# Convolution and gated-recurrence trunk with layer norms and routed mixture of experts

A Trainium2 kernel in raw Bass, and a series of changes to it. Each change is traced through the code, then its result is given.

Each engine runs its own hand-written program, and counted semaphores with `wait_ge` are the only order between engines. The trunk multiplies high and low halves of weights and activations into PSUM. ACT writes each high part, DVE the remainder, and PE adds three products per step. After the output projection, DVE applies the residual and the first layer norm, PE transposes the rows and computes router logits, and DVE derives two slots in `dest` for each token. GpSimd scatters rows into `xs`, and all engines then step through 16 expert blocks, plus up to seven overflow blocks counted in `plan`. SP streams the expert weights into `est`, ACT and DVE split them into `ehi` and `elo`, and the block outputs go to `ys`, from which rows are gathered, combined and normalised.

## The inputs

The reference program's inputs, by name, type and shape:

~~~text
x: float32 [1, 512, 1024]
w_in: float32 [1, 1024, 7680]
conv_a_w: float32 [1, 3, 1024]
w_branch_a: float32 [1, 1024, 1024]
conv_r_w: float32 [1, 4, 1280]
conv_r_b: float32 [1, 1280]
w_rg_a: float32 [1, 10, 128, 128]
b_rg_a: float32 [1, 10, 128]
w_rg_x: float32 [1, 10, 128, 128]
b_rg_x: float32 [1, 10, 128]
rg_lambda: float32 [1, 1280]
w_branch_r: float32 [1, 1280, 1024]
w_out: float32 [1, 1024, 1024]
ln1_g: float32 [1, 1024]
ln1_b: float32 [1, 1024]
w_router: float32 [1024, 16]
b_router: float32 [16]
w_exp_gate: float32 [1, 16, 1024, 512]
w_exp_up: float32 [1, 16, 1024, 512]
w_exp_down: float32 [1, 16, 512, 1024]
ln2_g: float32 [1, 1024]
ln2_b: float32 [1, 1024]
~~~

## The kernel

This version passes the check below. Parts that the changes do not touch are left out, as marked.

~~~python
from contextlib import ExitStack
import concourse.bass as bass
from concourse import mybir
P = 128
F32 = mybir.dt.float32
F32R = mybir.dt.float32r
BF16 = mybir.dt.bfloat16
I32 = mybir.dt.int32
U32 = mybir.dt.uint32
ACT = mybir.ActivationFunctionType
ALU = mybir.AluOpType
AX = mybir.AxisListType.X
ds = bass.ds
KIB = 1024
LN_EPS = 1e-5
GELU_A = 0.044715
GELU_S = 2.0 * 0.7978845608028654
class Chain:
    def __init__(self, eng, sem):
        self.eng, self.sem, self.n = eng, sem, 0
    def link(self, ins):
        ins.then_inc(self.sem, 1)
        self.n = self.n + 1
        self.eng.wait_ge(self.sem, self.n)
    def loop(self, trips, body, per):
        start = self.n
        with self.eng.Fori(0, trips) as i:
            self.n = i * per + start
            body(i)
        self.n = start + trips * per
def trunk_moe(nc, x, w_in, conv_a_w, w_branch_a, conv_r_w, conv_r_b, w_rg_a, b_rg_a, w_rg_x, b_rg_x,
              rg_lambda, w_branch_r, w_out, ln1_g, ln1_b, w_router, b_router,
              w_exp_gate, w_exp_up, w_exp_down, ln2_g, ln2_b, out):
    _, S, D = x.shape
    DR = conv_r_b.shape[1]
    NE, DF = w_exp_gate.shape[1], w_exp_gate.shape[3]
    GRP = 4
    NG = NE // GRP
    KD, KR, KF = D // P, DR // P, DF // P
    TT = S // P
    ALPHA = 2.0 ** 0.25
    BLOCKS = NE + (2 * S - 1) // (P + 1)
    ZEROS = 16 * (2 * BLOCKS - NE)
    assert (S, D, DR, NE, DF) == (512, 1024, 1280, 16, 512)
    COL_H, COL_B, COL_C = 0, D, 2 * D
    COL_XR, COL_YR = 3 * D, 3 * D + DR
    COL_GA, COL_GR = 3 * D + 2 * DR, 4 * D + 2 * DR
    N_XR = 0
    N_A = N_XR + KR
    N_BA = N_A + 3 * KD
    N_YR = N_BA + KD
    N_GA = N_YR + KR
    N_GR = N_GA + KD
    N_BR = N_GR + KD
    N_O = N_BR + KD
    HALVES = 2
    N_END = N_O + HALVES * KD
    SH = S // HALVES
# ... lines 59 to 64 left out
    xs = nc.dram_tensor("xs", (BLOCKS * P, D), F32, kind="Internal").ap()
    ys = nc.dram_tensor("ys", (BLOCKS * P, D), F32, kind="Internal").ap()
    with ExitStack() as ctx:
        base = (nc.sbuf_base + 31) // 32 * 32
        def at(name, kib, shape, dt=F32):
            return nc.alloc_sbuf_tensor_at(name, shape, dt, offset=base + int(kib * KIB))
        def sem(name):
            return ctx.enter_context(nc.semaphore(name))
# ... lines 73 to 108 left out
        iota_e = at("iota_e", 204.9375, [P, NE])
        stat = at("stat", 206, [P, 48])
        gates = at("gates", 205.125, [P, 2, TT])
        dest = at("dest", 205.1875, [P, 2, TT], U32)
        ones_b = at("ones_b", 205.5, [P, P], BF16)
        before_b = at("before_b", 205.75, [P, P], BF16)
        slots = at("slots", 206.25, [P, P])
        alpha_i = at("alpha_i", 206.75, [P, P])
        plan = at("plan", 205.25, [P, 8], I32)
        r16 = [at(f"r16_{i}", 154 + 0.25 * i, [P, TT, NE]) for i in range(20)]
        r4 = [at(f"r4_{i}", 159.5 + 0.0625 * i, [P, TT, NG]) for i in range(8)]
        r1 = [at(f"r1_{i}", 160 + 0.015625 * 2 * i, [P, TT]) for i in range(16)]
        sel = at("sel", 161, [P, TT, NE], BF16)
        r6 = at("r6", 161.25, [P, TT, NG, 6])
        onehot = at("onehot", 155.25, [P, 2, TT, NE])
        chosen = at("chosen", 155.75, [P, 2, TT, NE])
        rowsum = at("rowsum", 161.75, [P, 2, TT])
        x1T = at("x1T", 138, [P, TT, KD, P])
        ln1_gb = at("ln1_gb", 96, [P, 2, D])
        est = [at(f"est{s}", 8 * s, [P, 4, DF]) for s in range(6)]
        ehi = [at(f"ehi{s}", o, [P, 4, DF], F32R) for s, o in enumerate([48, 56, 64, 72, 108, 170])]
# ... lines 130 to 142 left out
        pairs = [ctx.enter_context(nc.psum_tensor(f"ps{n}", [P, 2, S], F32)) for n in "CDAB"]
# ... lines 144 to 243 left out
        C_CA = lambda k, j: k * KD + j
        C_CR = lambda k, j: 3 * KD + k * KR + j
        C_CB = 3 * KD + 4 * KR
        C_BA, C_BX, C_LAM = C_CB + KR, C_CB + 2 * KR, C_CB + 3 * KR
        NROW = C_LAM + KR
        block = ctx.enter_context(nc.Block())
        def load_expert(sp, b, s, expert=None, again=False):
            if again or b > 0:
                if s < 4:
                    sp.wait_ge(gu_lo, b * 4 + (s - 3))
                else:
                    sp.wait_ge(d_lo, b * 2 + (s - 5))
            if expert is not None:
                sp.wait_ge(gu_lo, 4 * NE)
            e = b if expert is None else expert
            w = (w_exp_gate, w_exp_up, w_exp_down)[s // 2]
            w = w[0, e] if isinstance(e, int) else w[0, ds(e, 1)].rearrange("a k n -> (a k) n")
            if s < 4:
                src = w.rearrange("(k p) n -> p k n", p=P)[:, 4 * (s % 2):4 * (s % 2) + 4, :]
            else:
                src = w.rearrange("(k p) n -> p k n", p=P)[:, :, (s - 4) * DF:(s - 3) * DF]
            sp.dma_start(est[s][:], src).then_inc(e_landed[s], 16)
        @block.sync
        def _(sp):
            for t in range(TT):
                sp.dma_start(x1[:, t, :], x2[t * P:(t + 1) * P, :]).then_inc(x_landed[t], 16)
            def load(N, p, src, K=KD):
                if not (isinstance(N, int) and N < 2):
                    sp.wait_ge(w_lo, N - 1)
                    sp.sem_inc(sp_step, 1)
                sp.dma_start(wst[p][:, 0:K, :], src).then_inc(w_landed[p], 16)
            def part(view, c0, j):
                if isinstance(j, int):
                    return view[:, :, c0 + j * P:c0 + (j + 1) * P]
                return view[:, :, ds(j * P + c0, P)]
            def load_rg(j, p):
                if not (isinstance(j, int) and j < 2):
                    sp.wait_ge(rgw_lo, j - 1)
                wa = w_rg_a[0, j] if isinstance(j, int) else w_rg_a[0, ds(j, 1)].rearrange("a i o -> (a i) o")
                wx = w_rg_x[0, j] if isinstance(j, int) else w_rg_x[0, ds(j, 1)].rearrange("a i o -> (a i) o")
                sp.dma_start(rg_st[p][:, 0, :], wa).then_inc(rg_landed[p], 16)
                sp.dma_start(rg_st[p][:, 1, :], wx).then_inc(rg_landed[p], 16)
            load(0, 0, part(win_v, COL_XR, 0))
            r = 0
            for src, n in ((conv_a_w[0].rearrange("k (j c) -> (k j) c", c=P), 3 * KD),
# ... lines 289 to 291 left out
                           (rg_lambda[0].rearrange("(j c) -> j c", c=P), KR)):
                sp.dma_start(rows[r:r + n, :], src).then_inc(rows_landed, 16)
                r += n
            load(1, 1, part(win_v, COL_XR, 1))
# ... lines 296 to 318 left out
            for n in range(HALVES * KD):
# ... lines 320 to 323 left out
                if n == 3:
                    sp.wait_ge(mf_done, KD)
                    for q, v in enumerate((ln1_g, ln1_b)):
                        sp.dma_start(ln1_gb[:, q, :], v.to_broadcast([P, D])).then_inc(ln1_landed, 16)
                if n in (6, 8, 10):
                    load_expert(sp, 0, n // 2)
            for s in range(6):
                load_expert(sp, 1, s)
            for s in range(4):
                load_expert(sp, 2, s)
            with sp.Fori(3, NE) as b:
                for s in range(4):
                    load_expert(sp, b, s, again=True)
                for s in (4, 5):
                    load_expert(sp, b - 1, s, again=True)
            for s in (4, 5):
                load_expert(sp, NE - 1, s)
            sp.wait_ge(plan_done, 1)
            more = sp.value_load(plan[0:1, 7:8], min_val=0, max_val=BLOCKS - NE)
            with sp.If(more > 0):
                with sp.Fori(0, more) as i:
                    e = sp.value_load(plan[0:1, ds(i, 1)], min_val=0, max_val=NE - 1)
                    for s in range(6):
                        load_expert(sp, i + NE, s, expert=e, again=True)
            for n, v in enumerate((ln2_g, ln2_b)):
                sp.dma_start(ln2_gb[:, n, :], v.to_broadcast([P, D])).then_inc(ln2_landed, 16)
            for t in range(TT):
# ... lines 351 to 354 left out
        def _(pool):
# ... lines 356 to 359 left out
            nc.gpsimd.iota(slots[:], pattern=[[1, P]], base=0, channel_multiplier=0,
                           allow_small_or_imprecise_dtypes=True).then_inc(pool_step, 1)
            pool.wait_ge(pool_step, 4)
            nc.gpsimd.affine_select(out=ident[:], in_=ones[:], compare_op=ALU.is_equal, fill=0.0,
                                    base=0, pattern=[[-1, P]], channel_multiplier=1).then_inc(masks, 1)
            nc.gpsimd.affine_select(out=before[:], in_=ones[:], compare_op=ALU.is_gt, fill=0.0,
                                    base=0, pattern=[[1, P]], channel_multiplier=-1).then_inc(masks, 1)
            pool.wait_ge(masks, 2)
            nc.gpsimd.tensor_copy(before_b[:], before[:]).then_inc(masks, 1)
            nc.gpsimd.tensor_copy(ones_b[:], ones[:]).then_inc(masks, 1)
            with pool.Fori(0, BLOCKS) as b:
                pool.wait_ge(tile_done, b + 1)
                pool.dma_start(xs[ds(b * P, P), :], zero[:]).then_inc(zero_done, 16)
            with pool.Fori(NE, BLOCKS) as b:
                pool.wait_ge(tile_done, b + (BLOCKS - NE + 1))
                pool.dma_start(ys[ds(b * P, P), :], zero[:]).then_inc(zero_done, 16)
            pool.wait_ge(zero_done, ZEROS)
            pool.wait_ge(dest_done, 1)
            for t in range(TT):
                for n in range(2):
                    pool.indirect_dma_start(
                        out=xs, out_offset=bass.IndirectOffsetOnAxis(ap=dest[:, n, t:t + 1], axis=0),
                        in_=x1[:, t, :], in_offset=None).then_inc(scat, 16)
            pool.wait_ge(scat, 16 * 2 * TT)
            def load_rows(b, first=False):
                if not first:
                    pool.wait_ge(xe_t, b)
                    pool.wait_ge(xe_t, 2)
                src = xs[b * P:(b + 1) * P, :] if isinstance(b, int) else xs[ds(b * P, P), :]
                pool.dma_start(xe[:], src).then_inc(xe_landed, 16)
            load_rows(1, first=True)
            with pool.Fori(2, NE) as b:
                load_rows(b)
            pool.wait_ge(plan_done, 1)
            more = pool.value_load(plan[0:1, 7:8], min_val=0, max_val=BLOCKS - NE)
            with pool.If(more > 0):
                with pool.Fori(0, more) as i:
                    load_rows(i + NE)
            pool.wait_ge(all_stored, 1)
            for t in range(TT):
                for n in range(2):
                    pool.indirect_dma_start(
                        out=yg[:, n, t, :], out_offset=None, in_=ys,
                        in_offset=bass.IndirectOffsetOnAxis(ap=dest[:, n, t:t + 1], axis=0)
                    ).then_inc(got[t], 16)
        @block.tensor
        def _(pe):
# ... lines 407 to 414 left out
            pe.wait_ge(xt_lo, TT)
            pe.transpose(psB[0][:, 0:NROW], rows[0:NROW, :], ident[0:NROW, 0:NROW]).then_inc(chan_t, 1)
            def product(bank, stat, moving, K, ready=None):
                (s_hi, s_lo), (m_hi, m_lo) = stat, moving
                for k in range(K):
                    if ready is not None:
                        pe.wait_ge(ready, k + 1)
                    pe.matmul(bank, s_hi[:, k, :], m_hi[:, k, :], start=(k == 0), stop=False)
                    pe.matmul(bank, s_hi[:, k, :], m_lo[:, k, :], start=False, stop=False)
                    mm = pe.matmul(bank, s_lo[:, k, :], m_hi[:, k, :], start=False, stop=(k == K - 1))
                return mm
            def tile(N, p, bank, moving, K=KD, ready=None):
                pe.wait_ge(w_lo, N + 1)
                product(bank, (whi[p], wlo[p]), moving, K, ready).then_inc(tile_done, 1)
            def xr(j, p, first=False):
                if not first:
                    pe.wait_ge(xc_done, j - 1)
                tile(j, p, psA[p], (xT_hi, xT_lo))
# ... lines 433 to 485 left out
            def back(t):
                if t >= 2:
                    pe.wait_ge(res_done, t - 1)
                for k in range(KD):
                    mm = pe.transpose(psC[t % 2][:, k // 4, (k % 4) * P:(k % 4 + 1) * P],
                                      yT[:, k, t * P:(t + 1) * P], ident[:])
                mm.then_inc(y_t, 1)
            def x1_back(t):
                pe.wait_ge(x1_done, t + 1)
                if t == 1:
                    pe.wait_ge(x1T_done, 1)
                for k in range(KD):
                    mm = pe.transpose(back_ps[t][:, k // 4, (k % 4) * P:(k % 4 + 1) * P],
                                      x1[:, t, k * P:(k + 1) * P], ident[:])
                mm.then_inc(x1_t, 1)
            def warm(n, bank=psB[1]):
                for _ in range(n):
                    pe.matmul(bank, ehi[0][:, 0, 0:P], ehi[0][:, 0, :], start=True, stop=True)
            def router(t):
                pe.wait_ge(x1T_done, t + 1)
                for k in range(KD):
                    mm = pe.matmul(psB[0][:, t * NE:(t + 1) * NE], x1T[:, t, k, :], wr[:, k, :],
                                   start=(k == 0), stop=(k == KD - 1))
                mm.then_inc(logit_done, 1)
            pe.wait_ge(gr_read, KD)
            pe.wait_ge(small_landed, 32)
            for h in range(HALVES):
                half = [buf[:, :, h * SH:(h + 1) * SH] for buf in (mg_hi, mg_lo)]
                for j in range(KD):
                    n = h * KD + j
                    if n >= 2:
                        pe.wait_ge(yT_done, n - 1)
                    tile(N_O + n, n % 2, psB[n % 2][:, 0:SH], half, ready=mg_l if n == 0 else None)
                    if n == KD:
                        pe.wait_ge(yT_done, KD)
                        back(0)
                        back(1)
            pe.wait_ge(yT_done, HALVES * KD)
            back(2)
            back(3)
            pe.wait_ge(gu_hi, 1)
            x1_back(0)
            warm(5)
            router(0)
            warm(3)
            x1_back(1)
            warm(5)
            router(1)
            warm(12)
            x1_back(2)
            warm(3)
            x1_back(3)
            router(2)
            warm(2)
            router(3)
            warm(30)
            pe.wait_ge(sel_done, 1)
            pe.wait_ge(masks, 4)
            for t in range(TT):
                for q in range(t):
                    pe.matmul(psB[1][:, t * NE:(t + 1) * NE], ones_b[:], sel[:, q, :],
                              start=(q == 0), stop=False)
                pe.matmul(psB[1][:, t * NE:(t + 1) * NE], before_b[:], sel[:, t, :], start=(t == 0), stop=True)
            for q in range(TT):
                mm = pe.matmul(psB[1][:, TT * NE:(TT + 1) * NE], ones_b[:], sel[:, q, :],
                               start=(q == 0), stop=(q == TT - 1))
            mm.then_inc(pos_done, 1)
            def rows_t(b):
                pe.wait_ge(xe_landed, b * 16)
                pe.wait_ge(xe_l, b)
                for k in range(KD):
                    mm = pe.transpose(psC[0][:, k // 4, (k % 4) * P:(k % 4 + 1) * P],
                                      xe[:, k * P:(k + 1) * P], ident[:])
                mm.then_inc(xe_t, 1)
            def gate_up(b, first=False):
                pe.wait_ge(xe_l, b + 1)
                for s in range(4):
                    if s % 2 == 0 and not first:
# ... lines 564 to 572 left out
            def hidden_t(b, first=False):
                pe.wait_ge(h_done, b + 1)
                if not first:
                    pe.wait_ge(h_l, b)
                for k in range(KF):
                    mm = pe.transpose(psC[1][:, 0, k * P:(k + 1) * P], hb[:, k * P:(k + 1) * P], ident[:])
                mm.then_inc(h_t, 1)
            def down(b, first=False):
                pe.wait_ge(h_l, b + 1)
                for s in range(2):
                    if not first:
                        pe.wait_ge(y_evac, b * 2 + (s - 1))
                    pe.wait_ge(d_lo, b * 2 + (s + 1))
                    for k in range(KF):
                        pe.matmul(psB[s], hT_hi[:, k, :], ehi[4 + s][:, k, :], start=(k == 0), stop=False)
                        pe.matmul(psB[s], hT_hi[:, k, :], elo[4 + s][:, k, :], start=False, stop=False)
                        mm = pe.matmul(psB[s], hT_lo[:, k, :], ehi[4 + s][:, k, :], start=False,
                                       stop=(k == KF - 1))
                    mm.then_inc(d_used, 1)
            warm(8, psB[0])
            pe.wait_ge(block0_done, 1)
            for k in range(KD):
                for t in range(TT):
                    mm = pe.matmul(psC[0][:, k // 4, (k % 4) * P:(k % 4 + 1) * P],
                                   x1[:, t, k * P:(k + 1) * P], block0[:, t, :],
                                   start=(t == 0), stop=(t == TT - 1))
            mm.then_inc(xe_t, 1)
            gate_up(0, first=True)
            rows_t(1)
# ... lines 602 to 606 left out
            with pe.Fori(2, NE - 1) as b:
                gate_up(b)
                rows_t(b + 1)
                down(b - 1)
                hidden_t(b)
            gate_up(NE - 1)
            down(NE - 2)
            hidden_t(NE - 1)
            down(NE - 1)
            pe.wait_ge(plan_done, 1)
            more = pe.value_load(plan[0:1, 7:8], min_val=0, max_val=BLOCKS - NE)
            with pe.If(more > 0):
                with pe.Fori(0, more) as i:
                    rows_t(i + NE)
                    gate_up(i + NE)
                    hidden_t(i + NE)
                    down(i + NE)
            pe.wait_ge(diag_done, 1)
            for t in range(TT):
# ... lines 626 to 637 left out
        def _(act):
            A = nc.scalar.activation
            def hi(N, p, K=KD, first=False):
                n, half = N
                act.wait_ge(w_landed[p], half * 16 + 16)
                if not first:
                    act.wait_ge(tile_done, n - 1)
                A(whi[p][:, 0:K, :], wst[p][:, 0:K, :], ACT.Copy).then_inc(w_hi, 1)
# ... lines 646 to 656 left out
            def conv_start(j, p, first=False):
                act.wait_ge(tile_done, j + 1)
                if not first:
                    act.wait_ge(ix_done, j - 1)
                A(xc[p][:], psA[p], ACT.Identity, bias=_col(chan, C_CB, j),
                  scale=_col(chan, C_CR(3, 0), j)).then_inc(xc_start, 1)
            def rg_round(j, p, first=False):
                j, half = j
                act.wait_ge(rg_landed[p], half * 32 + 32)
                if not first:
                    act.wait_ge(rg_done, j - 1)
                A(rg_hi[p][:], rg_st[p][:], ACT.Copy).then_inc(rgw_hi, 1)
            def xc_round(j, p, first=False):
                act.wait_ge(xc_done, j + 1)
                if not first:
                    act.wait_ge(rg_done, j)
                A(xc_hi[:], xc[p][:], ACT.Copy).then_inc(xc_h, 1)
            def sigmoids(j, p, first=False):
                act.wait_ge(rg_done, j + 1)
                if not first:
                    act.wait_ge(ix_done, j - 1)
                A(_tile(zbuf, j), psB[0], ACT.Sigmoid, bias=_col(chan, C_BA, j))
                A(ig[p][:], psB[1], ACT.Sigmoid, bias=_col(chan, C_BX, j)).then_inc(gate_done, 1)
            rg_round((0, 0), 0, first=True)
            rg_round((1, 0), 1, first=True)
# ... lines 682 to 696 left out
            QC = KR * S // 4
# ... lines 698 to 700 left out
            with act.Fori(0, KD // 2) as i:
                for q in range(2):
                    j, m = 2 * i + q, 3 * q
                    N = lambda n: (6 * i + (N_A + m + n), 3 * i + (N_A + m + n) // 2)
# ... lines 705 to 712 left out
                    if q == 0:
                        A(tf[:, ds(i * QC, QC)], zf[:, ds(i * QC, QC)], ACT.Tanh, scale=-0.5)
                        A(zf[:, ds(i * QC, QC)], zf[:, ds(i * QC, QC)], ACT.Exp).then_inc(a_done, 1)
                    hi(N(4), m % 2)
                    act.wait_ge(u_done, j + 1)
                    A(_tile(u_hi, j), tmp[3][:], ACT.Copy).then_inc(u_h, 1)
            act.wait_ge(zero_done, ZEROS)
            with act.Fori(0, KD // 2) as i:
                for p in range(2):
# ... lines 722 to 724 left out
                    if p == 0:
                        act.wait_ge(a_done, i + 1)
                        A(tf[:, ds(i * QC, QC)], tf[:, ds(i * QC, QC)], ACT.Sqrt).then_inc(sq_done, 1)
            act.wait_ge(bt_done, 4)
            with act.Fori(0, KR // 2) as i:
                for p in range(2):
                    j = 2 * i + p
                    act.wait_ge(tile_done, 2 * i + (N_YR + p + 1))
                    act.wait_ge(hg_done, 2 * i)
                    A(yr[p][:], psB[p], ACT.Copy).then_inc(y_sq, 1)
                    hi((2 * i + (N_YR + p + 2), i + (N_YR + p + 2) // 2), p)
                    act.wait_ge(y_q, j + 1)
                    A(tmp[2][:], tmp[1][:], ACT.Sigmoid, scale=GELU_S * GELU_A).then_inc(y_sig, 1)
            def hg_round(j):
                act.wait_ge(hg_done, j + 1)
                A(_tile(hg_hi, j), _tile(ibuf, j), ACT.Copy).then_inc(hg_h, 1)
# ... lines 741 to 750 left out
            def gr(i, last):
                for p in range(2):
                    act.wait_ge(tile_done, 2 * i + (N_GR + p + 1))
                    A(_tile(sgr, 2 * i + p), psB[p], ACT.Sigmoid).then_inc(gr_read, 1)
                    hi((2 * i + (N_GR + p + 2), i + (N_GR + p + 2) // 2), p, K=KR if last else KD)
            with act.Fori(0, KD // 2 - 1) as i:
                gr(i, False)
            gr(KD // 2 - 1, True)
            def br(i, last):
                for p in range(2):
                    hi((2 * i + (N_BR + p + 2), i + (N_BR + p + 2) // 2), p, K=KD if last else KR)
                    act.wait_ge(mf_done, 2 * i + (p + 1))
                    A(_tile(mg_hi, 2 * i + p), tmp[1][:], ACT.Copy).then_inc(mg_h, 1)
            with act.Fori(0, KD // 2 - 1) as i:
                br(i, False)
            br(KD // 2 - 1, True)
            def e_round(b, s, first=False):
                act.wait_ge(e_landed[s], b * 16 + 16)
                if not first:
                    if s < 4:
                        act.wait_ge(gu_used, b * 4 + (s - 3))
                    else:
                        act.wait_ge(d_used, b * 2 + (s - 5))
                A(ehi[s][:], est[s][:], ACT.Copy).then_inc(gu_hi if s < 4 else d_hi, 1)
            act.wait_ge(mg_l, KD)
            def x1_copy(t):
                act.wait_ge(x1_t, t + 1)
                A(x1T[:, t], back_ps[t][:].rearrange("p a (k c) -> p (a k) c", c=P), ACT.Copy).then_inc(x1T_done, 1)
            for n in range(HALVES * KD):
                N, h, j = N_O + n, n // KD, n % KD
                act.wait_ge(tile_done, N + 1)
                if N + 2 < N_END:
                    hi((N + 2, (N + 2) // 2), n % 2)
                A(yT[:, j, h * SH:(h + 1) * SH], psB[n % 2][:, 0:SH], ACT.Copy).then_inc(yT_done, 1)
                if n in (0, 1):
                    e_round(0, n, first=True)
                if n == 5:
                    e_round(0, 2, first=True)
                if n == 8:
                    e_round(0, 3, first=True)
                if n == 13:
                    _std(act, 0, var_done, std_done, stat, 0, 2)
            act.wait_ge(mg_l, KD)
            act.wait_ge(tile_done, N_END)
            x1_copy(0)
            x1_copy(1)
            _std(act, 1, var_done, std_done, stat, 0, 2)
            e_round(0, 4, first=True)
            act.wait_ge(y_t, TT)
            e_round(0, 5, first=True)
            x1_copy(2)
            x1_copy(3)
            act.wait_ge(lmax_done, 1)
            A(r16[1][:], r16[0][:], ACT.Exp).then_inc(exp_done, 1)
            def rows_round(b, first=False):
                act.wait_ge(xe_t, b + 1)
                if not first:
                    act.wait_ge(gu_used, b * 4)
                A(xe_hi[:], psC[0][:].rearrange("p a (k c) -> p (a k) c", c=P), ACT.Copy).then_inc(xe_h, 1)
            def silu(b, first=False):
                act.wait_ge(gu_used, b * 4 + 2)
                if not first:
                    act.wait_ge(h_done, b)
                A(sg[:], psA[0], ACT.Silu).then_inc(silu_done, 1)
            def hidden_round(b, first=False):
                act.wait_ge(h_t, b + 1)
                if not first:
                    act.wait_ge(d_used, b * 2)
                A(hT_hi[:], psC[1][:, 0, :].rearrange("p (k c) -> p k c", c=P), ACT.Copy).then_inc(h_h, 1)
            def y_out(b, s, first=False):
                act.wait_ge(d_used, b * 2 + (s + 1))
                if not first:
                    act.wait_ge(y_stored, b * 16)
                A(yb[:, s * DF:(s + 1) * DF], psB[s], ACT.Copy).then_inc(y_evac, 1)
                if s == 1:
                    dst = ys[b * P:(b + 1) * P, :] if isinstance(b, int) else ys[ds(act.snap(b * P), P), :]
                    act.wait_ge(y_evac, b * 2 + 2)
                    act.dma_start(dst, yb[:]).then_inc(y_stored, 16)
            rows_round(0, first=True)
            def turn(b, prev=True, first=False, first_prev=False):
                e_round(b + 1, 0)
                e_round(b + 1, 1)
                silu(b, first)
                e_round(b + 1, 2)
                rows_round(b + 1)
                e_round(b + 1, 3)
                for s in range(2):
                    if prev:
                        e_round(b, 4 + s)
                        y_out(b - 1, s, first_prev)
                hidden_round(b, first)
            turn(0, prev=False, first=True)
            turn(1, first_prev=True)
            with act.Fori(2, NE - 1) as b:
                turn(b)
            silu(NE - 1)
            e_round(NE - 1, 4)
            y_out(NE - 2, 0)
            hidden_round(NE - 1)
            e_round(NE - 1, 5)
            y_out(NE - 2, 1)
            for s in range(2):
                y_out(NE - 1, s)
            act.wait_ge(plan_done, 1)
            more = act.value_load(plan[0:1, 7:8], min_val=0, max_val=BLOCKS - NE)
            with act.If(more > 0):
                with act.Fori(0, more) as i:
                    b = i + NE
                    for s in range(4):
                        e_round(b, s)
                    rows_round(b)
                    silu(b)
                    for s in range(2):
                        e_round(b, 4 + s)
                    hidden_round(b)
                    for s in range(2):
# ... lines 867 to 872 left out
        def _(dve):
            V = nc.vector
            chain = Chain(dve, dve_step)
            def lo(N, p, K=KD):
                dve.wait_ge(w_hi, N + 1)
                V.tensor_tensor(wlo[p][:, 0:K, :], wst[p][:, 0:K, :], whi[p][:, 0:K, :],
                                ALU.subtract).then_inc(w_lo, 1)
# ... lines 880 to 886 left out
            dve.wait_ge(chan_t, 1)
            V.tensor_copy(chan[:, 0:NROW], psB[0][:, 0:NROW]).then_inc(chan_ready, 1)
            lo(1, 1)
            dve.wait_ge(decay_act, 2)
# ... lines 891 to 895 left out
            TERMS = 8
# ... lines 897 to 904 left out
            def rg_rest(j, p):
                dve.wait_ge(rgw_hi, j + 1)
                V.tensor_tensor(rg_lo[p][:], rg_st[p][:], rg_hi[p][:], ALU.subtract).then_inc(rgw_lo, 1)
            def conv_rest(j, p):
                dve.wait_ge(xc_start, j + 1)
                for k in (2, 1, 0):
                    d = 3 - k
                    ins = V.scalar_tensor_tensor(xc[p][:, d:S], psA[p][:, 0:S - d], _col(chan, C_CR(k, 0), j),
                                                 xc[p][:, d:S], ALU.mult, ALU.add)
                    if k:
                        chain.link(ins)
                ins.then_inc(xc_done, 1)
            def xc_rest(j, p):
                dve.wait_ge(xc_h, j + 1)
                V.tensor_tensor(xc_lo[:], xc[p][:], xc_hi[:], ALU.subtract).then_inc(xc_l, 1)
            def gates_of(j, p):
                dve.wait_ge(gate_done, j + 1)
                V.tensor_scalar(_tile(zbuf, j), _tile(zbuf, j), _col(decay[:, 0, :], 0, j), None, ALU.mult)
                V.tensor_tensor(_tile(ibuf, j), ig[p][:], xc[p][:], ALU.mult).then_inc(ix_done, 1)
# ... lines 924 to 943 left out
            QC = KR * S // 4
# ... lines 945 to 947 left out
            def gated_conv(i):
                for q in range(2):
                    j, m = 2 * i + q, 3 * q
                    N = 6 * i + (N_A + m)
# ... lines 952 to 970 left out
            def branch_a(i):
                for p in range(2):
                    lo(2 * i + (N_BA + p + 2), p)
                    if p == 0:
                        dve.wait_ge(sq_done, i + 1)
                        q = ds(i * QC, QC)
                        chain.link(V.scalar_tensor_tensor(tf[:, q], zf[:, q], 1.0, tf[:, q], ALU.add, ALU.mult))
                        V.tensor_tensor(xf[:, q], xf[:, q], tf[:, q], ALU.mult).then_inc(bt_done, 1)
# ... lines 979 to 995 left out
            def hg_rest(j):
                dve.wait_ge(hg_h, j + 1)
                V.tensor_tensor(_tile(hg_lo, j), _tile(ibuf, j), _tile(hg_hi, j), ALU.subtract).then_inc(hg_l, 1)
# ... lines 999 to 1007 left out
            def gr(i, last):
                for p in range(2):
                    lo(2 * i + (N_GR + p + 2), p, K=KR if last else KD)
# ... lines 1011 to 1015 left out
            def br(i, last):
                for p in range(2):
                    j = 2 * i + p
                    N = 2 * i + (N_BR + p)
# ... lines 1020 to 1029 left out
            lo(N_O + 1, 1)
            def e_rest(b, s):
                if s < 4:
                    dve.wait_ge(gu_hi, b * 4 + (s + 1))
                else:
                    dve.wait_ge(d_hi, b * 2 + (s - 3))
                V.tensor_tensor(elo[s][:], est[s][:], ehi[s][:], ALU.subtract).then_inc(gu_lo if s < 4 else d_lo, 1)
            def residual(t):
                dve.wait_ge(y_t, t + 1)
                for h in range(2):
                    ins = V.scalar_tensor_tensor(x1[:, t, h * S:(h + 1) * S], x1[:, t, h * S:(h + 1) * S],
                                                 ALPHA, psC[t % 2][:, h, :], ALU.mult, ALU.add)
                ins.then_inc(res_done, 1)
            def moments(halves, u):
                for h, half in enumerate(halves):
                    V.bn_stats(stat[:, 12 * u + 6 * h:12 * u + 6 * h + 6], half).then_inc(stats_done, 1)
            def variance(u, n, count):
                dve.wait_ge(stats_done, count)
                for v in range(u, u + n):
                    ins = V.bn_aggr(stat[:, 24 + 2 * v:26 + 2 * v],
                                    stat[:, 12 * v:12 * v + 12].rearrange("p (a c) -> p a c", c=6))
                chain.link(ins)
                for v in range(u, u + n):
                    ins = V.tensor_scalar(stat[:, 28 + v:29 + v], stat[:, 25 + 2 * v:26 + 2 * v], LN_EPS, None,
                                          ALU.add)
                ins.then_inc(var_done, 1)
            def rstd(u, n, count):
                v, s0, w0, s2, s3, r0 = (stat[:, c + u:c + u + n] for c in (28, 30, 32, 34, 36, 38))
                dve.wait_ge(std_done, count)
                chain.link(V.reciprocal(w0, s0))
                chain.link(V.tensor_tensor(s2, v, w0, ALU.mult))
                chain.link(V.tensor_tensor(s2, s2, s0, ALU.add))
                chain.link(V.tensor_scalar(s3, s2, 0.5, None, ALU.mult))
                chain.link(V.reciprocal(r0, s3))
            def scale_rows(row, src, u, gb, done):
                chain.link(V.scalar_tensor_tensor(row, src, stat[:, 24 + 2 * u:25 + 2 * u], gb[:, 0, :],
                                                  ALU.subtract, ALU.mult))
                V.scalar_tensor_tensor(row, row, stat[:, 38 + u:39 + u], gb[:, 1, :],
                                       ALU.mult, ALU.add).then_inc(done, 1)
            for n in range(HALVES * KD):
                if N_O + n + 2 < N_END:
                    lo(N_O + n + 2, n % 2)
                if n in (3, 4):
                    e_rest(0, n - 3)
                if n in (9, 10):
                    residual(n - 9)
                if n in (11, 12):
                    dve.wait_ge(res_done, n - 10)
                    moments(_halves(x1[:, n - 11, :], S), n - 11)
                if n == 12:
                    variance(0, 2, 4)
            dve.wait_ge(ln1_landed, 32)
            rstd(0, 2, 1)
            for u in range(2):
                scale_rows(x1[:, u, :], x1[:, u, :], u, ln1_gb, x1_done)
            for u in range(2):
                residual(2 + u)
                dve.wait_ge(res_done, 3 + u)
                moments(_halves(x1[:, 2 + u, :], S), u)
            variance(0, 2, 8)
            rstd(0, 2, 2)
            for u in range(2):
                scale_rows(x1[:, 2 + u, :], x1[:, 2 + u, :], u, ln1_gb, x1_done)
            dve.wait_ge(x1_done, TT)
            for s in (2, 3, 4):
                e_rest(0, s)
            dve.wait_ge(small_landed, 32)
            def b16(v):
                return v[:].unsqueeze(2).to_broadcast([P, TT, NE])
            def tt(o, a, b, op):
                chain.link(V.tensor_tensor(o, a, b, op))
            def red(o, a, op):
                chain.link(V.tensor_reduce(o, a, AX, op))
            k0, key = r1[3], r1[4]
            ex, iota3 = r16[1], iota_e[:].unsqueeze(1).to_broadcast([P, TT, NE])
# ... lines 1105 to 1120 left out
            def first_of(o, idx, vals, width, best, scratch):
                bb = best[:].unsqueeze(2).to_broadcast([P, TT, width])
                it = iota_e[:, 0:width].unsqueeze(1).to_broadcast([P, TT, width])
                tt(scratch, vals, bb, ALU.is_lt)
                chain.link(V.scalar_tensor_tensor(scratch, scratch, 99.0, it, ALU.mult, ALU.add))
                red(idx[:], scratch, ALU.min)
                tt(o, it, idx[:].unsqueeze(2).to_broadcast([P, TT, width]), ALU.is_equal)
# ... lines 1128 to 1174 left out
            V.tensor_copy(dest[:], rowsum[:]).then_inc(dest_done, 1)
            more_n = BLOCKS - NE
            below, owner = chosen[:].rearrange("p a t e -> p (a t) e")[:, 0:more_n], rowsum[:].rearrange("p a t -> p (a t)")[:, 0:more_n]
            dve.wait_ge(dest_done, 1)
            tt(below, inc.unsqueeze(1).to_broadcast([P, more_n, NE]),
               iota_e[:, 0:more_n].unsqueeze(2).to_broadcast([P, more_n, NE]), ALU.is_le)
            red(owner, below, ALU.add)
            chain.link(V.tensor_scalar(owner, owner, float(NE - 1), None, ALU.min))
            chain.link(V.tensor_copy(plan[:, 0:more_n], owner))
            V.tensor_copy(plan[:, 7:8], inc[:, NE - 1:NE]).then_inc(plan_done, 1)
            e_rest(0, 5)
            def rows_rest(b):
                dve.wait_ge(xe_h, b + 1)
                V.tensor_tensor(xe_lo[:], psC[0][:].rearrange("p a (k c) -> p (a k) c", c=P), xe_hi[:],
                                ALU.subtract).then_inc(xe_l, 1)
            def hidden(b, first=False):
                dve.wait_ge(silu_done, b + 1)
                dve.wait_ge(gu_used, b * 4 + 4)
                if not first:
                    dve.wait_ge(h_t, b)
                V.tensor_tensor(hb[:], sg[:], psA[1], ALU.mult).then_inc(h_done, 1)
            def hidden_rest(b):
                dve.wait_ge(h_h, b + 1)
                V.tensor_tensor(hT_lo[:], psC[1][:, 0, :].rearrange("p (k c) -> p k c", c=P), hT_hi[:],
                                ALU.subtract).then_inc(h_l, 1)
            rows_rest(0)
            def turn(b, prev=True, first=False):
                for s in range(3):
                    e_rest(b + 1, s)
                hidden(b, first)
                rows_rest(b + 1)
                e_rest(b + 1, 3)
                if prev:
                    e_rest(b, 4)
                    e_rest(b, 5)
                hidden_rest(b)
            turn(0, prev=False, first=True)
            with dve.Fori(1, NE - 1) as b:
                turn(b)
            hidden(NE - 1)
            e_rest(NE - 1, 4)
            hidden_rest(NE - 1)
            e_rest(NE - 1, 5)
            dve.wait_ge(plan_done, 1)
            more = dve.value_load(plan[0:1, 7:8], min_val=0, max_val=BLOCKS - NE)
            with dve.If(more > 0):
                with dve.Fori(0, more) as i:
                    b = i + NE
                    for s in range(4):
                        e_rest(b, s)
                    rows_rest(b)
                    hidden(b)
                    e_rest(b, 4)
                    e_rest(b, 5)
                    hidden_rest(b)
            for t in range(TT):
                for n in range(2):
                    V.tensor_scalar(diag[:, n, t, :], ident[:], gates[:, n, t:t + 1], None, ALU.mult)
            V.tensor_scalar(alpha_i[:], ident[:], ALPHA, None, ALU.mult).then_inc(diag_done, 1)
            dve.wait_ge(ln2_landed, 32)
            def summed(t):
                dve.wait_ge(sum_done, t + 1)
                moments([pairs[t][:, h, :] for h in range(2)], t % 2)
                variance(t % 2, 1, 2 * TT + 2 * t + 2)
            summed(0)
            for t in range(TT):
# ... lines 1241 to 1243 left out
                scale_rows(yg[:, 0, t, :], pairs[t][:].rearrange("p a s -> p (a s)"), t % 2, ln2_gb, out_ready)
def _halves(row, S):
    return [row[:, h * S:(h + 1) * S] for h in range(2)]
def _std(act, count, var_done, std_done, stat, u, n):
    act.wait_ge(var_done, count + 1)
    act.activation(stat[:, 30 + u:30 + u + n], stat[:, 28 + u:28 + u + n], ACT.Sqrt).then_inc(std_done, 1)
def _tile(buf, j):
    if isinstance(j, int):
        return buf[:, j, :]
    return buf[:, ds(j, 1), :].rearrange("p a s -> p (a s)")
def _col(buf, c0, j):
    if isinstance(j, int):
        return buf[:, c0 + j:c0 + j + 1]
    return buf[:, ds(j + c0, 1)]
_INS = ["x", "w_in", "conv_a_w", "w_branch_a", "conv_r_w", "conv_r_b", "w_rg_a", "b_rg_a", "w_rg_x",
        "b_rg_x", "rg_lambda", "w_branch_r", "w_out", "ln1_g", "ln1_b", "w_router", "b_router",
        "w_exp_gate", "w_exp_up", "w_exp_down", "ln2_g", "ln2_b"]
def kernel(**inputs):
# ... lines 1262 to 1267 left out
    for name in _INS:
        a = _np.ascontiguousarray(inputs[name])
        arrays[f"in_{name}_dram"] = a
        args.append(nc.dram_tensor(f"in_{name}_dram", a.shape, _mybir.dt.from_np(a.dtype), kind="ExternalInput").ap())
    shape = inputs["x"].shape
    args.append(nc.dram_tensor("out_dram", shape, _mybir.dt.float32, kind="ExternalOutput").ap())
# ... lines 1274 to 1277 left out
~~~

## The check

Each version is built for the chip and then run in the instruction-level simulator with its race detector on. The run must end, and the outputs must be finite and agree with the reference within bounds. A version can fail by a data race (a PSUM bank conflict among them), a semaphore race, a deadlock, NaN or inf, wrong values, a read of memory that it has not written, or a refusal by the build. The simulator fills memory that was never written with NaN and refuses most reads of bytes that still belong to an earlier tile.

## Change 1, to the kernel above

~~~diff
--- before.py
+++ after.py
@@ -523,22 +523,14 @@
             pe.wait_ge(yT_done, HALVES * KD)
             back(2)
             back(3)
-            pe.wait_ge(gu_hi, 1)
             x1_back(0)
-            warm(5)
             router(0)
-            warm(3)
             x1_back(1)
-            warm(5)
             router(1)
-            warm(12)
             x1_back(2)
-            warm(3)
             x1_back(3)
             router(2)
-            warm(2)
             router(3)
-            warm(30)
             pe.wait_ge(sel_done, 1)
             pe.wait_ge(masks, 4)
             for t in range(TT):
@@ -589,7 +581,6 @@
                         mm = pe.matmul(psB[s], hT_lo[:, k, :], ehi[4 + s][:, k, :], start=False,
                                        stop=(k == KF - 1))
                     mm.then_inc(d_used, 1)
-            warm(8, psB[0])
             pe.wait_ge(block0_done, 1)
             for k in range(KD):
                 for t in range(TT):
~~~

The change deletes every `warm` call in the tensor-engine program, along with the `pe.wait_ge(gu_hi, 1)` that stood before `x1_back(0)`. Two things are to be checked: whether the remaining waits order each PE access to `psB[0]`, `psB[1]` and `ehi[0]` against the other engines, and whether every column of `psB[0]` and `psB[1]` that is later read is written by `router` or the position matmuls.

The last 16 projection tiles fill `psB[n % 2][:, 0:SH]`, and ACT empties each with a copy that increments `yT_done`. PE passes `pe.wait_ge(yT_done, HALVES * KD)`, a count of 16, before `back(2)`, so no ACT read of either bank is open when `router(0)` or the position matmuls write. The next writer is `down(0)`, behind `h_l` at 1 from `hidden_rest(0)`, which DVE issues after routing and its `dve.wait_ge(dest_done, 1)`. The deleted `gu_hi` wait guarded the reads of `ehi[0]` in `warm`. `gate_up(0)` waits for `xe_l` at 1 from `rows_rest(0)`, and DVE gets there only through `e_rest(0, 0)`, which waits for `gu_hi` at 1.

`router(t)` writes 16 columns for each of four tiles, columns 0 to 63 of `psB[0]`. The five position groups write columns 0 to 79 of `psB[1]`. Each group's first matmul has `start` true, so no sum uses what `warm` left. The Trainium skill's PSUM page says that this flag clears bits, not data, so finished groups keep their values.

Verdict: it passes the check.

Result: the version passed the check.

## Change 2, on top of change 1

This one passes the check and is taken as given; a later change starts from it.

~~~diff
--- before.py
+++ after.py
@@ -498,9 +498,6 @@
                     mm = pe.transpose(back_ps[t][:, k // 4, (k % 4) * P:(k % 4 + 1) * P],
                                       x1[:, t, k * P:(k + 1) * P], ident[:])
                 mm.then_inc(x1_t, 1)
-            def warm(n, bank=psB[1]):
-                for _ in range(n):
-                    pe.matmul(bank, ehi[0][:, 0, 0:P], ehi[0][:, 0, :], start=True, stop=True)
             def router(t):
                 pe.wait_ge(x1T_done, t + 1)
                 for k in range(KD):
~~~

## Change 3, to the kernel above

~~~diff
--- before.py
+++ after.py
@@ -1198,12 +1198,14 @@
                 V.tensor_tensor(hT_lo[:], psC[1][:, 0, :].rearrange("p (k c) -> p k c", c=P), hT_hi[:],
                                 ALU.subtract).then_inc(h_l, 1)
             rows_rest(0)
-            def turn(b, prev=True, first=False):
-                for s in range(3):
-                    e_rest(b + 1, s)
+            def turn(b, nxt=True, prev=True, first=False):
+                if nxt:
+                    for s in range(3):
+                        e_rest(b + 1, s)
                 hidden(b, first)
-                rows_rest(b + 1)
-                e_rest(b + 1, 3)
+                if nxt:
+                    rows_rest(b + 1)
+                    e_rest(b + 1, 3)
                 if prev:
                     e_rest(b, 4)
                     e_rest(b, 5)
@@ -1211,10 +1213,7 @@
             turn(0, prev=False, first=True)
             with dve.Fori(1, NE - 1) as b:
                 turn(b)
-            hidden(NE - 1)
-            e_rest(NE - 1, 4)
-            hidden_rest(NE - 1)
-            e_rest(NE - 1, 5)
+            turn(NE - 1, nxt=False)
             dve.wait_ge(plan_done, 1)
             more = dve.value_load(plan[0:1, 7:8], min_val=0, max_val=BLOCKS - NE)
             with dve.If(more > 0):
~~~

The change folds the vector engine's last expert block into `turn` through a `nxt` argument, so `e_rest(NE - 1, 5)` now precedes `hidden_rest(NE - 1)`. Two things are to be checked: whether ACT can reach `e_round(NE - 1, 5)` without needing the `h_l` increment of `hidden_rest(NE - 1)`, and whether `turn` issues the same steps as before for every earlier block.

`e_rest(NE - 1, 5)` waits for `d_hi` at 15 * 2 + 2 = 32, which `e_round(NE - 1, 5)` supplies. On ACT that step follows `hidden_round(NE - 1)` and itself waits for `e_landed[5]` at 256 and `d_used` at 30. The load waits for `d_lo` at 30, from `e_rest(14, 5)`, and `d_used` reaches 30 in `down(14)`. `hidden_round(15)` needs `h_t` at 16 from `hidden_t(15)`, which needs `h_done` at 16 from `hidden(15)`, ahead on DVE, and `h_l` at 15 from `hidden_rest(14)`. The sixteenth `h_l` is first awaited by `down(15)`, later on PE. So ACT reaches `e_round(15, 5)` without `hidden_rest(15)`, and the swapped order closes no circle.

`nxt` defaults to `True`, and both guarded pieces then run in their old positions. `turn(0, prev=False, first=True)` passes `prev` and `first` by keyword, so the new second parameter captures neither, and the loop calls `turn(b)` for blocks 1 to 14. The last call skips the steps for block 16 and issues `hidden`, two `e_rest` and `hidden_rest` once each, leaving the totals of `d_lo` and `h_l` unchanged.

Verdict: it passes the check.

Result: the version passed the check.

## Change 4, on top of change 2

~~~diff
--- before.py
+++ after.py
@@ -115,6 +115,7 @@
         slots = at("slots", 206.25, [P, P])
         alpha_i = at("alpha_i", 206.75, [P, P])
         plan = at("plan", 205.25, [P, 8], I32)
+        full = at("full", 205.3125, [P, BLOCKS], I32)
         r16 = [at(f"r16_{i}", 154 + 0.25 * i, [P, TT, NE]) for i in range(20)]
         r4 = [at(f"r4_{i}", 159.5 + 0.0625 * i, [P, TT, NG]) for i in range(8)]
         r1 = [at(f"r1_{i}", 160 + 0.015625 * 2 * i, [P, TT]) for i in range(16)]
@@ -338,7 +339,7 @@
                     load_expert(sp, b - 1, s, again=True)
             for s in (4, 5):
                 load_expert(sp, NE - 1, s)
-            sp.wait_ge(plan_done, 1)
+            sp.wait_ge(plan_done, 2)
             more = sp.value_load(plan[0:1, 7:8], min_val=0, max_val=BLOCKS - NE)
             with sp.If(more > 0):
                 with sp.Fori(0, more) as i:
@@ -381,16 +382,28 @@
                         out=xs, out_offset=bass.IndirectOffsetOnAxis(ap=dest[:, n, t:t + 1], axis=0),
                         in_=x1[:, t, :], in_offset=None).then_inc(scat, 16)
             pool.wait_ge(scat, 16 * 2 * TT)
+            PH = P // 2
+            def rows_of(buf, b, r0, n):
+                if isinstance(b, int):
+                    return buf[b * P + r0:b * P + r0 + n, :]
+                return buf[ds(b * P + r0, n), :]
             def load_rows(b, first=False):
                 if not first:
                     pool.wait_ge(xe_t, b)
                     pool.wait_ge(xe_t, 2)
-                src = xs[b * P:(b + 1) * P, :] if isinstance(b, int) else xs[ds(b * P, P), :]
-                pool.dma_start(xe[:], src).then_inc(xe_landed, 16)
+                pool.dma_start(xe[0:PH, :], rows_of(xs, b, 0, PH)).then_inc(xe_landed, 16)
+                if first:
+                    pool.dma_start(xe[PH:P, :], rows_of(xs, b, PH, PH)).then_inc(xe_landed, 16)
+                else:
+                    flag = pool.value_load(full[0:1, ds(b, 1)], min_val=0, max_val=1)
+                    with pool.If(flag > 0):
+                        pool.dma_start(xe[PH:P, :], rows_of(xs, b, PH, PH)).then_inc(xe_landed, 16)
+                    with pool.If(flag < 1):
+                        pool.dma_start(xe[PH:PH + 1, :], rows_of(xs, b, PH, 1)).then_inc(xe_landed, 16)
             load_rows(1, first=True)
+            pool.wait_ge(plan_done, 2)
             with pool.Fori(2, NE) as b:
                 load_rows(b)
-            pool.wait_ge(plan_done, 1)
             more = pool.value_load(plan[0:1, 7:8], min_val=0, max_val=BLOCKS - NE)
             with pool.If(more > 0):
                 with pool.Fori(0, more) as i:
@@ -540,7 +553,7 @@
                                start=(q == 0), stop=(q == TT - 1))
             mm.then_inc(pos_done, 1)
             def rows_t(b):
-                pe.wait_ge(xe_landed, b * 16)
+                pe.wait_ge(xe_landed, b * 32)
                 pe.wait_ge(xe_l, b)
                 for k in range(KD):
                     mm = pe.transpose(psC[0][:, k // 4, (k % 4) * P:(k % 4 + 1) * P],
@@ -601,7 +614,7 @@
             down(NE - 2)
             hidden_t(NE - 1)
             down(NE - 1)
-            pe.wait_ge(plan_done, 1)
+            pe.wait_ge(plan_done, 2)
             more = pe.value_load(plan[0:1, 7:8], min_val=0, max_val=BLOCKS - NE)
             with pe.If(more > 0):
                 with pe.Fori(0, more) as i:
@@ -783,13 +796,13 @@
             x1_copy(0)
             x1_copy(1)
             _std(act, 1, var_done, std_done, stat, 0, 2)
-            e_round(0, 4, first=True)
-            act.wait_ge(y_t, TT)
-            e_round(0, 5, first=True)
             x1_copy(2)
             x1_copy(3)
             act.wait_ge(lmax_done, 1)
             A(r16[1][:], r16[0][:], ACT.Exp).then_inc(exp_done, 1)
+            e_round(0, 4, first=True)
+            act.wait_ge(y_t, TT)
+            e_round(0, 5, first=True)
             def rows_round(b, first=False):
                 act.wait_ge(xe_t, b + 1)
                 if not first:
@@ -839,7 +852,7 @@
             y_out(NE - 2, 1)
             for s in range(2):
                 y_out(NE - 1, s)
-            act.wait_ge(plan_done, 1)
+            act.wait_ge(plan_done, 2)
             more = act.value_load(plan[0:1, 7:8], min_val=0, max_val=BLOCKS - NE)
             with act.If(more > 0):
                 with act.Fori(0, more) as i:
@@ -1079,7 +1092,7 @@
             for u in range(2):
                 scale_rows(x1[:, 2 + u, :], x1[:, 2 + u, :], u, ln1_gb, x1_done)
             dve.wait_ge(x1_done, TT)
-            for s in (2, 3, 4):
+            for s in (2, 3, 4, 5):
                 e_rest(0, s)
             dve.wait_ge(small_landed, 32)
             def b16(v):
@@ -1169,8 +1182,9 @@
             red(owner, below, ALU.add)
             chain.link(V.tensor_scalar(owner, owner, float(NE - 1), None, ALU.min))
             chain.link(V.tensor_copy(plan[:, 0:more_n], owner))
+            chain.link(V.memset(full[:], 1))
+            V.tensor_scalar(full[:, 0:NE], cnt, float(P // 2), None, ALU.is_gt).then_inc(plan_done, 1)
             V.tensor_copy(plan[:, 7:8], inc[:, NE - 1:NE]).then_inc(plan_done, 1)
-            e_rest(0, 5)
             def rows_rest(b):
                 dve.wait_ge(xe_h, b + 1)
                 V.tensor_tensor(xe_lo[:], psC[0][:].rearrange("p a (k c) -> p (a k) c", c=P), xe_hi[:],
@@ -1203,7 +1217,7 @@
             e_rest(NE - 1, 4)
             hidden_rest(NE - 1)
             e_rest(NE - 1, 5)
-            dve.wait_ge(plan_done, 1)
+            dve.wait_ge(plan_done, 2)
             more = dve.value_load(plan[0:1, 7:8], min_val=0, max_val=BLOCKS - NE)
             with dve.If(more > 0):
                 with dve.Fori(0, more) as i:
~~~

The change adds half-block row loads steered by `full`, moves `e_rest(0, 5)` ahead of routing on DVE, and moves `e_round(0, 4)` and `e_round(0, 5)` behind the `lmax_done` wait on ACT. Two things are to be checked: whether the DVE waits on `d_hi` and the ACT wait on `lmax_done` form no cycle, and whether each `load_rows` adds 32 to `xe_landed`.

On ACT the order is now `x1_copy(3)`, `act.wait_ge(lmax_done, 1)`, the `ACT.Exp` of `r16[0]`, then `e_round(0, 4, first=True)`. The exponent's input comes from the router logits in PSUM, which GpSimd cannot read by the Trainium skill's PSUM page, so DVE prepares it. Those logits need `x1T_done`, hence `x1_done`, which the `scale_rows` calls raise. On DVE the last `scale_rows` that raises `x1_done` is followed by `dve.wait_ge(x1_done, TT)` and the loop `for s in (2, 3, 4, 5)`, ahead of routing. Steps 2 and 3 pass, because `gu_hi` reaches 4 in ACT's projection loop. Step 4 waits for `d_hi` at 0 * 2 + 1 = 1, and the first increment of `d_hi` is `e_round(0, 4)`.

The counts in `load_rows` are sound: 16 for the lower half and 16 from the second load of block 1, or from exactly one flag branch for later blocks, make 32, against `b * 32` in `rows_t`. GpSimd never gets there, since it first waits for `dest_done`.

ACT holds `e_round(0, 4)` behind `lmax_done`, still 0. DVE holds routing behind `d_hi`, still 0. Each waits for an increment that the other has queued behind its own wait.

Verdict: it deadlocks.

Result: the version deadlocked.

~~~text
DeadlockException: Deadlock detected!
simulate(): machine quiescent with 9 timeline(s) still parked — deadlock:
  Core 0: ACT waits for DVE, DVE waits for ACT.
  The program has branches, so an instruction said to be still to come may never run.
  Core 0: ACT is stuck at I-3877 (Activation, kernel.py:802): lmax_done (Sem165) is 0 and must be >= 1. DVE I-4868 (TensorTensor, kernel.py:1110) would add 1, but comes 5 instructions after I-4859, where DVE is stuck.
  Core 0: DVE is stuck at I-4859 (TensorTensor, kernel.py:1037): d_hi (Sem183) is 0 and must be >= 1. ACT I-3879 (Activation, kernel.py:775) would add 1, but comes 1 instruction after I-3877, where ACT is stuck; 9 more instructions would add to it.
[cut]
~~~
